# A change to a kernel

A Trainium2 kernel in raw Bass. Each change is traced through the code before it is run; then its result is given, and at the end why.

## The inputs

From the reference program:

~~~python
D_MODEL = 1024
BATCH = 1
SEQ = 256
DEPTH = 2
N_HEADS = 16
N_KV_GROUPS = 2
HEADS_PER_GROUP = N_HEADS // N_KV_GROUPS
HEAD_DIM = 64
N_KV_PARTS = 6
N_BRANCH = 3
L_CMP = 32
STRIDE_CMP = 16
L_SLC = 64
N_SEL = 16
WINDOW = 512
Q_CHUNK = 64
CONV_WIDTH = 31
FFN_HIDDEN = -(-(8 * D_MODEL) // (3 * 256)) * 256
EPS = 1e-6
NEG = -1e30
FORCE = 1e9
DEPTH_2 = 1
N_MEM = 256
D_MIX = D_MODEL
ML_HEADS = 4
ML_DH = D_MIX // 2 // ML_HEADS
ML_W = ML_HEADS * ML_DH
ML_CHUNK = 64
CONV_W = 4
FX_HEADS = 8
FX_DH = (D_MIX - ML_W) // FX_HEADS
FX_W = FX_HEADS * FX_DH
Q_BLOCK = 128
X_HEADS = 4
X_DH = D_MODEL // X_HEADS
D_FF = 4 * D_MODEL
IN_SIZES = (2 * ML_W, ML_W, ML_W, ML_HEADS, ML_HEADS, FX_W, FX_W, FX_W, FX_HEADS)
IN_COLS = 4 * ML_W + 2 * ML_HEADS + 3 * FX_W + FX_HEADS
_drawn_inputs = setup_inputs
def setup_inputs(seed=0):
    out = dict(first_inputs(seed))
    for name, value in second_inputs(seed + 1).items():
        if name != "x":
            out[name + "_2"] = value
    return out
def setup_inputs(seed=0):
    import zlib
    import numpy as np
    out = dict(_drawn_inputs(seed))
    spreads = {}
    factors = {'a_ln_b': 3.12,
     'cmp_pos_k': 8.0,
     'b_norm': 4.921,
     'ml_conv_b_2': 8.0,
     'ml_b_i_2': 64.0,
     'ml_b_f_2': 34.936,
     'fx_b_f_2': 26.168,
     'ln_x_2': 5.077,
     'ln_mem_2': 3.583}
    for name, (base, spread) in spreads.items():
        noise = np.random.default_rng([zlib.crc32(name.encode()), seed]).standard_normal(out[name].shape)
        drawn = base * np.exp(spread * noise) if base else spread * noise
        out[name] = __import__('jax').numpy.asarray(drawn.astype(out[name].dtype))
    for name, factor in factors.items():
        out[name] = (out[name] * factor).astype(out[name].dtype)
    return out
~~~

## The kernel

This version passes the check below. Parts that the changes do not touch are left out, as marked.

~~~python
from contextlib import ExitStack
import concourse.bass as bass
from concourse import mybir
F32 = mybir.dt.float32
F32R = mybir.dt.float32r
ACT = mybir.ActivationFunctionType
ALU = mybir.AluOpType
AX = mybir.AxisListType
P = 128
S, D = 256, 1024
TT = S // P
KT = D // P
EPS = 1e-6
NEG = -1e30
TAPS, TAPS2 = 31, 4
# ... lines 16 to 18 left out
HEADS, GROUPS, DH = 16, 2, 64
NCMP = 15
MLH, MLD = 4, 128
FXH = 8
XH = 4
# ... lines 24 to 30 stand in the diff
VECS = [("a_norm", 8), ("a_pw1_b", 16), ("a_dw_b", 8), ("a_ln_g", 8), ("a_ln_b", 8),
        ("kv_norm", 8), ("b_norm", 8), ("ffn_norm", 16), ("final_norm", 8), ("ln1_2", 8),
        ("ml_conv_b_2", 8), ("ln_x_2", 8), ("ln_mem_2", 8), ("ln2_2", 8)]
CONV, FFN0, NSA, FFN1, MID, IN2, MEM, CROSS, FF, LAST = range(10)
def build_kernel(nc, a, out):
    col, n = {}, 0
    for name, rows in VECS:
        col[name] = n
# ... lines 39 to 41 left out
    with ctx:
        def sb(name, shape, dt=F32):
            return ctx.enter_context(nc.sbuf_tensor(name, shape, dt))
        def halves(name, shape):
            return sb(name + "_hi", shape, F32R), sb(name + "_lo", shape, F32R)
        def sem(name):
            return ctx.enter_context(nc.semaphore(name))
        raw = [sb(f"raw{i}", [P, SLOT]) for i in range(RAWS)]
# ... lines 50 to 52 left out
        xn = halves("xn", [P, KT, S])
        ffa = halves("ffa", [P, 4, S])
        act = sb("act", [P, 7184])
        actf = act[:, :]
        PAD = TAPS - 1
# ... lines 58 to 64 left out
        ident = sb("ident", [P, P])
        ones = sb("ones", [P, P])
        mean_w = sb("mean_w", [P, P])
        vecT = sb("vecT", [P, P])
        tapT = sb("tapT", [P, KT, TAPS + TAPS2])
# ... lines 70 to 80 left out
        ptf = pt[:, :, :].rearrange("p a b -> p (a b)")
# ... lines 82 to 98 left out
        bank = [ctx.enter_context(nc.psum_tensor(f"bank{i}", [P, 512], F32)) for i in range(8)]
        def weights_of(i):
            return pt[:, i % 4, :] if i % 4 < 2 else scaled[:, i % 4 - 2, :]
        def scores_of(i):
            return soft[:, i % 4, :] if i % 4 < 3 else gain_row[:, 0:800]
        vecs = ptf[:, 0:P]
# ... lines 105 to 115 stand in the diff
        k2 = vf[:, 0:1024].rearrange("p (g b k) -> p g b k", g=GROUPS, b=2)
        vtok = vf[:, 1024:1536].rearrange("p (t b c) -> p t b c", t=TT, b=2)
        memk = actf[:, 0:2048].rearrange("p (f m) -> p f m", m=S)
        memv = actf[:, 2048:4096].rearrange("p (t c) -> p t c", t=TT)
        MLV = MLD + 1
        mlv = actf[:, 4096:4096 + TT * MLH * MLV].rearrange("p (t h c) -> p t h c", t=TT, c=MLV)
        mlo = actf[:, 5136:6160].rearrange("p (t c) -> p t c", t=TT)
        fxv = actf[:, 6160:7184].rearrange("p (t c) -> p t c", t=TT)
        row = scaled[0:FXH, :, :].rearrange("p a b -> p (a b)").rearrange("p (r t) -> p r t", t=S)
        memraw = actf[:, 0:2048].rearrange("p (t n) -> p t n", t=TT)
# ... lines 126 to 128 left out
        NSA_PIECES = [slice(256, 271), slice(0, 128), slice(128, 256),
                      slice(272, 287), slice(288, 544), slice(544, 800)]
        raw_loaded = [sem(f"raw_loaded{i}") for i in range(RAWS)]
# ... lines 132 to 139 left out
        small_loaded = sem("small_loaded")
        mem_loaded = sem("mem_loaded")
        gains_loaded = sem("gains_loaded")
        last_gain_loaded = sem("last_gain_loaded")
        xn_hi = sem("xn_hi")
# ... lines 145 to 150 stand in the diff
        o_hi = sem("o_hi")
        gates_copied = sem("gates_copied")
        out_stored = sem("out_stored")
        pool_step = sem("pool_step")
        consts_built = sem("consts_built")
# ... lines 156 to 162 left out
        xn_ready = sem("xn_ready")
        acc_done = sem("acc_done")
        out_ready = sem("out_ready")
        pre_turned = sem("pre_turned")
        pre_copied = sem("pre_copied")
# ... lines 168 to 175 stand in the diff
        squared = sem("squared")
        squares_summed = sem("squares_summed")
        halved = sem("halved")
        std_ready = sem("std_ready")
        normed = sem("normed")
# ... lines 181 to 307 left out
        def splitter(emit):
            at = [0]
# ... lines 310 to 329 left out
        def h_count(k, t):
            return TT * h_order.index(k) + t + 1
# ... lines 332 to 335 left out
        def tok(t):
            return slice(P * t, P * t + P)
        block = ctx.enter_context(nc.Block())
        vec_loads, tap_loads = [], []
        for name, rows in VECS:
            s = a[name]
            vec_loads.append((vecs[col[name]:col[name] + rows, :],
                              s.rearrange("(k p) -> k p", p=P) if len(s.shape) == 1 else
                              s.rearrange("a (k p) -> (a k) p", p=P)))
        tap_loads.append((taps[0:TAPS, :], a["a_dw_w"][0]))
        tap_loads.append((taps[TAPS:TAPS + TAPS2, :], a["ml_conv_w_2"][0]))
        for b, name in enumerate(("cmp_pos_k", "cmp_pos_v")):
            for g in range(2):
                tap_loads.append((pos[:, P * b + DH * g:P * b + DH * g + DH], a[name]))
        pool_loads, act_loads, sp_loads = vec_loads[0:3], vec_loads[3:9], vec_loads[9:]
        @block.sync
        def _(sp):
# ... lines 353 to 358 stand in the diff
                    if is_split[last]:
# ... lines 360 to 365 stand in the diff
                    for dst, src in sp_loads:
                        sp.dma_start(dst, src).then_inc(vecs_loaded_sp, 16)
                    for dst, src in tap_loads:
                        sp.dma_start(dst, src).then_inc(taps_loaded, 16)
            for t in range(TT):
                sp.wait_ge(out_ready, t + 1)
                sp.dma_start(out[0].rearrange("(t p) n -> p t n", p=P)[:, t, :],
                             scaled[:, t, :]).then_inc(out_stored, 16)
            sp.wait_ge(out_stored, 32)
        @block.gpsimd
        def _(pool):
            nc.gpsimd.memset(ident[:, :], 0.0).then_inc(pool_step, 1)
# ... lines 378 to 380 left out
            nc.gpsimd.affine_select(out=ident[:, :], in_=ident[:, :], compare_op=ALU.not_equal, fill=1.0,
                                    base=0, pattern=[[-1, P]], channel_multiplier=1).then_inc(consts_built, 1)
            for dst, src in pool_loads:
                pool.dma_start(dst, src).then_inc(vecs_loaded_pool, 16)
            def root(k):
                for t in range(TT):
                    c = TT * k + t
                    pool.wait_ge(ss_ready, c + 1)
                    nc.gpsimd.tensor_scalar(msq[:, c:c + 1], ssq[:, c:c + 1], EPS, None,
                                            ALU.add).then_inc(ms_ready, 1)
# ... lines 391 to 406 left out
            def mask(m, pattern, base, step):
                nc.gpsimd.affine_select(out=m, in_=m, compare_op=ALU.is_ge, fill=NEG, base=base,
                                        pattern=pattern, channel_multiplier=step).then_inc(consts_built, 1)
# ... lines 410 to 420 left out
            for i in range(HEADS):
                slope = 2.0 ** (-8.0 * (i + 1) / HEADS)
                nc.gpsimd.tensor_scalar(biases[:, i, 0:3 * P], dist8[:, :], slope, None, ALU.mult)
                nc.gpsimd.tensor_scalar(biases[:, i, 3 * P:3 * P + 32],
                                        dist8c[:, :, :].rearrange("p a b -> p (a b)"), slope, None,
                                        ALU.mult).then_inc(bias_built, 1)
            pool.wait_ge(h_ready, h_count(NSA, 0))
            nc.gpsimd.memset(ptf[:, 0:2 * 32 * 2 * NCMP], 0.0).then_inc(window_zero, 1)
# ... lines 429 to 431 left out
            nc.gpsimd.tensor_scalar(den[:, 4, :], den[:, 3, :], 1.0 / MLD, EPS, ALU.mult,
                                    ALU.add).then_inc(ml_ms, 1)
# ... lines 434 to 438 left out
        def _(sc):
            for dst, src in act_loads:
                sc.dma_start(dst, src).then_inc(vecs_loaded, 16)
            def split(c, m):
                sc.wait_ge(raw_loaded[c % RAWS], loads_through(c))
# ... lines 444 to 446 left out
                nc.scalar.activation(split_slot[m % SPLITS][0][:, 0:n], raw[c % RAWS][:, 0:n],
                                     ACT.Copy).then_inc(split_hi, 1)
            through = splitter(split)
            def squares(k, src, ready, together=False):
                idx = turning.index(k) if k in turning else None
                def diagonal(t):
# ... lines 453 to 455 left out
                    nc.scalar.activation(root_diag[:, t, :], ident[:, :], ACT.Copy,
                                         scale=rstd[:, TT * k + t:TT * k + t + 1]).then_inc(root_diag_ready, 1)
                for t in range(TT):
                    ready(t)
                    nc.scalar.activation(scaled[:, t, :], src[:, t, :], ACT.Square, scale=D ** -0.5,
# ... lines 461 to 469 left out
            def take_hi(k, which=0):
                name, off = gains[k][which]
                for n in range(4):
                    if which == 0:
                        sc.wait_ge(turned, 4 * turning.index(k) + n + 1)
                    for kt in (2 * n, 2 * n + 1):
                        g = col[name] + off + kt
                        x = nc.scalar.activation(xn[0][:, kt, :], bank[n][:, S * (kt % 2):S * (kt % 2) + S], ACT.Copy,
                                                 scale=vecT[:, g:g + 1])
                    x.then_inc(xn_hi, 1)
                if k in stage_before and which == 0:
                    through(last_before(k) + 3)
            sc.wait_ge(consts_built, 1)
            squares(CONV, h, lambda t: sc.wait_ge(x_loaded[t], 16), together=True)
# ... lines 484 to 497 stand in the diff
                if ft >= 4:
                    sc.wait_ge(glu_done, ft - 3)
# ... lines 500 to 509 stand in the diff
            sc.dma_start(pw2_row, a["a_pw2_b"]).then_inc(small_loaded, 16)
            sc.wait_ge(pads_zero, 1)
# ... lines 512 to 528 stand in the diff
                                     ACT.Square).then_inc(squared, 1)
            sc.wait_ge(stat_done, 2)
            nc.scalar.activation(softf[:, 0:S], bank[1][:, 0:S], ACT.Sqrt, bias=eps_col[:, :]).then_inc(std_ready, 1)
            for ft in range(KT):
                sc.wait_ge(normed, ft // 2 + 1)
                nc.scalar.activation(v[:, ft, :], v[:, ft, :], ACT.Silu,
                                     bias=vecT[:, col["a_ln_b"] + ft:col["a_ln_b"] + ft + 1],
                                     scale=vecT[:, col["a_ln_g"] + ft:col["a_ln_g"] + ft + 1]
                                     ).then_inc(silu_ready, 1)
            def ffn_act(which):
                stage = f"ffn{which}"
                for ft in range(FT):
                    through(chunk_of[stage + "_in"][ft] + 2)
                    n, b = UP0[stage] + ft, slice(S * (ft % 4), S * (ft % 4) + S)
                    sc.wait_ge(up_done, n + 1)
                    nc.scalar.activation(softf[:, b], bank[ft % 4][:, 0:S], ACT.Silu).then_inc(gate_act, 1)
                    sc.wait_ge(glu_done, n + 1)
                    if ft >= 4:
                        sc.wait_ge(*freed[chunk_of[stage + "_out"][ft // 2 - 2]])
                    nc.scalar.activation(ffa[0][:, ft % 4, :], ptf[:, b], ACT.Copy).then_inc(ffa_hi, 1)
# ... lines 549 to 553 left out
            def nsa_exp(i):
                s = scores_of(i)
                sc.wait_ge(shifted, i + 1)
                for n, piece in enumerate(NSA_PIECES):
                    x = nc.scalar.activation(s[:, piece], s[:, piece], ACT.Exp, scale=-1.0,
                                             bias=nmax[:, i % 2, n:n + 1], accum_out=rsum[:, i % 2, n:n + 1])
# ... lines 560 to 563 left out
            for half in range(2):
                nc.scalar.activation(k2[DH * half:DH * half + DH, 1, :, :].rearrange("p b k -> p (b k)"),
                                     bank[5][DH:P, :], ACT.Copy).then_inc(kv_act, 1)
# ... lines 567 to 573 left out
            for b in range(4):
# ... lines 575 to 578 left out
                nc.scalar.activation(qTf[:, 512 * b:512 * b + 512], bank[Q_BANK[b]][:, :],
                                     ACT.Copy).then_inc(q_ready, 1)
                if b == 0:
# ... lines 582 to 584 left out
                    nc.scalar.activation(vcmp[:, :], bank[7][0:NCMP, P:2 * P], ACT.Copy).then_inc(kv_act, 1)
            def nsa_evac(i):
# ... lines 587 to 591 left out
                nc.scalar.activation(dst[0:NCMP, 768 + P:1024], bank[5][0:NCMP, 384:512],
                                     ACT.Copy).then_inc(pt_act, 1)
            def out_hi(pv, dst, src):
                sc.wait_ge(pv_done, pv)
                nc.scalar.activation(dst, src, ACT.Copy).then_inc(o_hi, 1)
# ... lines 597 to 609 left out
            sc.dma_start(gain_row[:, :], a["final_norm"].rearrange("(a n) -> a n", a=1)
                         .broadcast_to([P, D])).then_inc(gains_loaded, 16)
# ... lines 612 to 616 left out
            sc.dma_start(gain_row[:, :], a["ln_f_2"].rearrange("(a n) -> a n", a=1)
                         .broadcast_to([P, D])).then_inc(last_gain_loaded, 16)
# ... lines 619 to 621 left out
            for b in range(4):
                through(chunk_of["ml_qk"][b] + 2)
                sc.wait_ge(in2_done, b + 1)
                nc.scalar.activation(u[:, 2 * b:2 * b + 2, PAD:PAD + S],
                                     bank[b][:, :].rearrange("p (f t) -> p f t", f=2),
                                     ACT.Copy).then_inc(in2_act, 1)
# ... lines 628 to 635 left out
            for b in range(4):
                through(chunk_of["fx_q"][0] + b + 2)
                sc.wait_ge(in2_done, 7 + b)
                nc.scalar.activation(qTf[:, 512 * b:512 * b + 512], bank[b][:, :], ACT.Copy).then_inc(in2_act, 1)
# ... lines 640 to 646 left out
            def memory_evac(b):
# ... lines 648 to 650 left out
                nc.scalar.activation(dst, bank[XKV_BANK[b]][:, :], ACT.Copy).then_inc(xkv_act, 1)
# ... lines 652 to 657 left out
            def mlstm_exp(i):
# ... lines 659 to 661 left out
                nc.scalar.activation(w[:, S:3 * P], w[:, S:3 * P], ACT.Exp,
                                     bias=rcol[:, 1, i:i + 1]).then_inc(ml_exp, 1)
# ... lines 664 to 672 left out
            def fx_exp(i):
# ... lines 674 to 677 left out
                nc.scalar.activation(s[:, P:3 * P], s[:, P:3 * P], ACT.Exp, scale=-1.0,
                                     bias=nmax[:, i % 2, 1:2],
                                     accum_out=rsum[:, i % 2, 1:2]).then_inc(exp_done, 1)
            def fx_evac(i):
# ... lines 682 to 687 left out
                nc.scalar.activation(pt[:, i % 2, 0:3 * P], bank[6 + i % 2][:, 0:3 * P],
                                     ACT.Copy).then_inc(pt_act, 1)
# ... lines 690 to 701 left out
            for t in range(TT):
                sc.wait_ge(ml_turned, t + 1)
                nc.scalar.activation(xn[0][:, 0:MLH, tok(t)], bank[4 + t][:, :].rearrange("p (h c) -> p h c", h=MLH),
                                     ACT.Copy).then_inc(o_hi, 1)
# ... lines 706 to 715 left out
            for b in range(4):
# ... lines 717 to 721 left out
                nc.scalar.activation(qTf[:, 512 * b:512 * b + 512], bank[b][:, :], ACT.Copy).then_inc(q_ready, 1)
            def x_evac(i):
# ... lines 724 to 727 left out
                nc.scalar.activation(pt[:, i % 2, 0:512], bank[6 + i % 2][:, :], ACT.Copy).then_inc(pt_act, 1)
# ... lines 729 to 739 left out
            for g in range(D_FF // S):
# ... lines 741 to 745 left out
                sc.wait_ge(glu_done, n + 1)
                if g >= 2:
                    sc.wait_ge(*freed[chunk_of["ff_out"][g - 2]])
                nc.scalar.activation(ffa[0][:, 2 * (g % 2):2 * (g % 2) + 2, :].rearrange("p f t -> p (f t)"),
                                     ptf[:, 512 * (g % 4):512 * (g % 4) + 512], ACT.Copy).then_inc(ffa_hi, 1)
            h_squares(LAST)
        @block.vector
        def _(ve):
            links = [0]
            def link(x):
                links[0] += 1
                x.then_inc(dve_link, 1)
                ve.wait_ge(dve_link, links[0])
            def less_hi(dst, src, hi):
                return nc.vector.tensor_tensor(dst, src, hi.bitcast(F32), ALU.subtract)
            def split(c, m):
                ve.wait_ge(split_hi, m + 1)
                n, (hi, lo) = used_cols[c], split_slot[m % SPLITS]
                less_hi(lo[:, 0:n], raw[c % RAWS][:, 0:n], hi[:, 0:n]).then_inc(split_lo, 1)
            through = splitter(split)
            def take(k, which=0):
                name, off = gains[k][which]
                for n in range(4):
                    ve.wait_ge(xn_hi, xn_before[k] + 4 * which + n + 1)
                    for kt in (2 * n, 2 * n + 1):
                        g = col[name] + off + kt
                        x = nc.vector.scalar_tensor_tensor(
                            out=xn[1][:, kt, :], in0=bank[n][:, S * (kt % 2):S * (kt % 2) + S],
                            scalar=vecT[:, g:g + 1], in1=xn[0][:, kt, :].bitcast(F32),
                            op0=ALU.mult, op1=ALU.subtract)
                    x.then_inc(xn_ready, 1)
            def add(k):
                last = last_before(k)
                through(last + 1)
                for n, (t, c) in enumerate(ends(k)):
                    if t and c == (0 if k in (NSA, MID, LAST) else 1):
                        through(last + 2)
                    ve.wait_ge(acc_done, 4 * residuals.index(k) + n + 1)
                    part = h[:, t, 512 * c:512 * c + 512]
                    x = nc.vector.tensor_tensor(part, part, bank[4 + 2 * t + c][:, :], ALU.add)
                    if c == 1:
# ... lines 787 to 792 stand in the diff
            through(0)
            take(CONV)
            def glu_pw1(ft):
                through(chunk_of["pw1"][ft] + 2)
                ve.wait_ge(gate_act, ft + 1)
                b = col["a_pw1_b"] + ft
                nc.vector.scalar_tensor_tensor(
                    out=u[:, ft, PAD:PAD + S], in0=bank[ft % 4][:, 0:S], scalar=vecT[:, b:b + 1],
                    in1=softf[:, S * (ft % 4):S * (ft % 4) + S], op0=ALU.add, op1=ALU.mult).then_inc(glu_done, 1)
            glu_pw1(0)
            ve.wait_ge(pre_turned, 2)
            nc.vector.tensor_copy(tapT[:, :, :].rearrange("p k c -> p (k c)"),
                                  bank[5][:, 0:KT * (TAPS + TAPS2)]).then_inc(pre_copied, 1)
            ve.wait_ge(pre_turned, 3)
# ... lines 807 to 842 stand in the diff
            for j in range(2):
                part = v[:, 4 * j:4 * j + 4, :]
                nc.vector.tensor_tensor(part, part, bank[0][:, 0:S].unsqueeze(1).broadcast_to([P, 4, S]),
                                        ALU.subtract).then_inc(centred, 1)
            for j in range(2):
                ve.wait_ge(squared, j + 1)
                x = nc.vector.tensor_tensor(actf[:, D * j:D * j + 512], actf[:, D * j:D * j + 512],
                                            actf[:, D * j + 512:D * j + D], ALU.add)
# ... lines 851 to 853 left out
            link(x)
            link(nc.vector.tensor_tensor(actf[:, 0:512], actf[:, 0:512], actf[:, D:D + 512], ALU.add))
            nc.vector.tensor_tensor(actf[:, 0:S], actf[:, 0:S], actf[:, S:2 * S], ALU.add).then_inc(squares_summed, 1)
            ve.wait_ge(std_ready, 1)
            link(nc.vector.reciprocal(softf[:, S:2 * S], softf[:, 0:S]))
            def normalise(g):
                part = v[:, 2 * g:2 * g + 2, :]
                nc.vector.tensor_tensor(part, part, softf[:, S:2 * S].unsqueeze(1).broadcast_to([P, 2, S]),
                                        ALU.mult).then_inc(normed, 1)
            def silu_halves(g):
                ve.wait_ge(silu_ready, 2 * g + 2)
                part = (slice(None), slice(2 * g, 2 * g + 2))
# ... lines 866 to 878 left out
            def glu(which):
                stage = f"ffn{which}"
                for ft in range(FT):
# ... lines 882 to 884 left out
                    nc.vector.tensor_tensor(ptf[:, b], bank[ft % 4][:, S:2 * S], softf[:, b],
                                            ALU.mult).then_inc(glu_done, 1)
                    ve.wait_ge(ffa_hi, FT * which + ft + 1)
                    less_hi(ffa[1][:, ft % 4, :], ptf[:, b], ffa[0][:, ft % 4, :]).then_inc(ffa_ready, 1)
# ... lines 889 to 893 left out
            for b in range(2):
                kv = bank[4][:, S * b:S * b + S].rearrange("p (n l) -> p l n", l=16)
                for part in range(2):
                    ls = slice(16 * part, 16 * part + 16)
                    for g in range(GROUPS):
                        half = slice(DH * g, DH * g + DH)
                        nc.vector.tensor_tensor(window[half, b, ls, g, :], kv[half, :, part:part + NCMP],
                                                posT[half, b, ls].unsqueeze(2).broadcast_to([DH, 16, NCMP]),
                                                ALU.add).then_inc(window_ready, 1)
# ... lines 903 to 917 left out
            def nsa_shift(i):
# ... lines 919 to 922 left out
                for n, piece in enumerate(NSA_PIECES):
                    t, branch = n // 3, n % 3
                    if branch == 0:
                        src, bias = bank[i % 2][:, piece], biases[:, i, 3 * P + 16 * t:3 * P + 16 * t + NCMP]
                    elif t == 0:
                        src, bias = bank[i % 2][:, piece], biases[:, i, 0:P]
                    else:
                        src, bias = bank[2 + i % 2][:, S * (branch - 1):S * branch], biases[:, i, P:3 * P]
                    x = nc.vector.tensor_tensor_reduce(out=scores_of(i)[:, piece], in0=src, in1=bias,
                                                       scale=-DH ** -0.5, scalar=3e38, op0=ALU.add, op1=ALU.min,
# ... lines 933 to 937 left out
            def nsa_coef(i):
                ve.wait_ge(inverse_ready, i + 1)
                nc.vector.tensor_tensor(coef[:, i % 2, :].rearrange("p (t n) -> p t n", t=TT),
                                        rcol[:, 0, 0:6].rearrange("p (t n) -> p t n", t=TT),
                                        gate_of[:, :, :, i], ALU.mult).then_inc(coef_ready, 1)
# ... lines 943 to 983 left out
            for t in range(TT):
                ve.wait_ge(rstd_ready, TT * MID + t + 1)
                nc.vector.scalar_tensor_tensor(out=h[:, t, :], in0=h[:, t, :],
                                               scalar=rstd[:, TT * MID + t:TT * MID + t + 1], in1=gain_row[:, :],
                                               op0=ALU.mult, op1=ALU.mult).then_inc(h_ready, 1)
# ... lines 989 to 991 left out
            for group in range(2):
                through(chunk_of["ml_qk"][2 * group + 1] + 2)
                ve.wait_ge(in2_act, 2 * group + 2)
                for j in range(TAPS2):
                    for f in range(4):
                        ft = 4 * group + f
                        src = u[:, ft, PAD - TAPS2 + 1 + j:PAD - TAPS2 + 1 + j + S]
                        tap = tapT[:, ft, TAPS + j:TAPS + j + 1]
# ... lines 1000 to 1033 left out
            nc.vector.scalar_tensor_tensor(out=row[:, 2:4, :], in0=row[:, 0:2, :], scalar=-1.0, in1=row[:, 0:2, :],
                                           op0=ALU.mult, op1=ALU.min).then_inc(rows_done, 1)
            through(chunk_of["xkv_k"][3])
            ve.wait_ge(act_link, 1)
            nc.vector.tensor_scalar(row[:, 4:6, :], row[:, 2:4, :], 1.0, None, ALU.add).then_inc(rows_done, 1)
# ... lines 1039 to 1053 left out
            nc.vector.scalar_tensor_tensor(out=row[:, 2, :], in0=row[:, 5, :], scalar=-1.0, in1=row[:, 6, :],
                                           op0=ALU.mult, op1=ALU.subtract).then_inc(rows_done, 1)
# ... lines 1056 to 1059 left out
            def ml_shifted(i):
# ... lines 1061 to 1064 left out
                nc.vector.tensor_tensor(w[:, S:3 * P], m[:, P:S], causalT[:, S:3 * P], ALU.add).then_inc(ml_shift, 1)
            def ml_weighed(i):
# ... lines 1067 to 1069 left out
                nc.vector.scalar_tensor_tensor(out=pt[:, i % 2, 0:3 * P], in0=bank[2 * (i % 2)][:, 0:3 * P],
                                               scalar=MLD ** -0.5, in1=soft[:, i % 2, 0:3 * P],
                                               op0=ALU.mult, op1=ALU.mult).then_inc(ml_weight, 1)
# ... lines 1073 to 1099 left out
            def fx_shift(i):
# ... lines 1101 to 1105 left out
                nc.vector.tensor_tensor_reduce(out=s[:, 0:P], in0=b[:, 0:P], in1=causal[:, 0:P],
                                               scale=-DH ** -0.5, scalar=3e38, op0=ALU.add, op1=ALU.min,
                                               accum_out=nmax[:, i % 2, 0:1])
                nc.vector.tensor_tensor_reduce(out=s[:, P:3 * P], in0=b[:, P:3 * P], in1=causal[:, P:3 * P],
                                               scale=-DH ** -0.5, scalar=3e38, op0=ALU.add, op1=ALU.min,
# ... lines 1111 to 1125 left out
            for i in range(FXH):
# ... lines 1127 to 1132 left out
                if i == 1:
                    ve.wait_ge(act_link, 4)
                    nc.vector.tensor_reduce(den[:, 3, :], mlsq, AX.X, ALU.add).then_inc(ml_sq, 1)
                if i == 4:
# ... lines 1137 to 1139 left out
                    for t in range(TT):
                        nc.vector.tensor_tensor(numv[:, t, :, 0:MLD], numv[:, t, :, 0:MLD],
                                                mlo[:, t, :].rearrange("p (h c) -> p h c", h=MLH),
                                                ALU.mult).then_inc(ml_out, 1)
# ... lines 1144 to 1150 left out
            def x_shift(i):
# ... lines 1152 to 1154 left out
                nc.vector.tensor_scalar(nmax[:, i % 2, 2:4], nmax[:, i % 2, 0:2], XSCALE, None,
                                        ALU.mult).then_inc(shifted, 1)
# ... lines 1157 to 1174 left out
            for g in range(D_FF // S):
# ... lines 1176 to 1178 left out
                nc.vector.scalar_tensor_tensor(out=ptf[:, b], in0=bank[g % 4][:, :], scalar=0.0,
                                               in1=softf[:, 512 * (g % 3):512 * (g % 3) + 512],
                                               op0=ALU.max, op1=ALU.mult).then_inc(glu_done, 1)
# ... lines 1182 to 1187 left out
            for t in range(TT):
                ve.wait_ge(rstd_ready, TT * LAST + t + 1)
                nc.vector.scalar_tensor_tensor(out=scaled[:, t, :], in0=h[:, t, :],
                                               scalar=rstd[:, TT * LAST + t:TT * LAST + t + 1], in1=gain_row[:, :],
                                               op0=ALU.mult, op1=ALU.mult).then_inc(out_ready, 1)
        @block.tensor
        def _(te):
            mm = nc.tensor.matmul
            turn_of = [0]
            def weights(stage, n, k, unsplit=False):
# ... lines 1198 to 1200 left out
                if not is_split[c]:
                    te.wait_ge(raw_loaded[c % RAWS], loads_through(c))
# ... lines 1203 to 1205 left out
            def used(c, x):
# ... lines 1207 to 1272 left out
            def down(stage, g, count, ready):
                c, w = weights(stage, g, 2)
                te.wait_ge(ffa_ready, ready)
                for t in range(TT):
                    for half in range(2):
                        for q in range(2):
                            kt = 2 * g + q
                            x = mm3(bank[4 + 2 * t + half][:, :], part(ffa, ALL, kt % 4, tok(t)),
                                    part(w, ALL, q, slice(512 * half, 512 * half + 512)),
# ... lines 1282 to 1284 left out
                if 2 * g + 2 < count:
                    used(c, x)
# ... lines 1287 to 1290 left out
            nc.tensor.transpose(bank[4][:, 0:P], vecs, ident[:, :]).then_inc(pre_turned, 1)
            turn(CONV)
            def turn_taps():
                te.wait_ge(taps_loaded, 16 * len(tap_loads))
                m = TAPS + TAPS2
                for k in range(KT):
                    x = nc.tensor.transpose(bank[5][:, m * k:m * k + m], taps[:, P * k:P * k + P], ident[0:m, 0:m])
                x.then_inc(pre_turned, 1)
# ... lines 1299 to 1329 stand in the diff
            mm(bank[1][:, 0:S], mean_w[:, :], actf[:, 0:S], start=True, stop=True).then_inc(stat_done, 1)
            te.wait_ge(small_loaded, 16 * 6)
            residual_product("pw2", bias=True, ready=lambda kt: (silu_lo, kt // 2 + 1))
            def ffn(k, which):
                stage = f"ffn{which}"
                turn(k)
                for g in range(FC + 1):
                    if g < FC:
                        for ft in (2 * g, 2 * g + 1):
                            feature_pair(stage + "_in", ft, ft % 4,
                                         (glu_done, UP0[stage] + ft - 3) if ft >= 4 else None,
# ... lines 1341 to 1347 left out
            c, w = weights("kv", 2, KT)
            for t in range(TT):
                x = tokens(bank[6][:, S * t:S * t + S], w, ALL, t)
            used(c, x)
# ... lines 1352 to 1410 left out
            def nsa_pv(p):
# ... lines 1412 to 1425 left out
                for e in range(2):
                    mm(dst[e], vcmp[:, d], w[e][0:NCMP, 768:1024], start=False, stop=True).then_inc(pv_done, 1)
# ... lines 1428 to 1470 left out
            def mlstm_score(i):
# ... lines 1472 to 1476 left out
                mm(s[:, S:3 * P], v[:, 4 + i, P:S], v[:, i, P:S], start=True, stop=True).then_inc(ml_score, 1)
            def mlstm_pv(i):
# ... lines 1479 to 1484 left out
                mm(dst[:, MLV:2 * MLV], p[:, S:3 * P], mlv[:, 1, i, :], start=False, stop=True).then_inc(ml_num, 1)
            te.wait_ge(xkv_act, 3)
            te.wait_ge(qk_ready, KT)
# ... lines 1488 to 1535 left out
            def fx_pv(i):
# ... lines 1537 to 1543 left out
                mm(dst[:, P:S], fxv[:, 1, d], pt[:, i % 2, S:3 * P], start=False, stop=True).then_inc(pv_done, 1)
# ... lines 1545 to 1587 left out
            def x_pv(i):
                te.wait_ge(pt_act, HEADS + FXH + i + 1)
                for half in range(2):
                    at = S * i + P * half
# ... lines 1592 to 1629 left out
~~~

## The check

Each version is built for the chip and then run in the instruction-level simulator with its race detector on. The run must end, and the outputs must be finite and agree with the reference within bounds. A version can fail by a data race, a semaphore race, a deadlock, NaN or inf, wrong values, a read of memory that it has not written, or a refusal by the build. The simulator fills memory that was never written with NaN and refuses most reads of bytes that still belong to an earlier tile.

## Change 1, to the kernel above

~~~diff
--- before.py
+++ after.py
@@ -24,7 +24,6 @@
 D_FF = 4 * D
 RAWS, SPLITS = 4, 3
 SLOT = 2048
-TAPG = 8
 XSCALE = (D // XH) ** -0.5
 Q_BANK = [0, 1, 4, 5]
 XKV_BANK = [0, 1, 2, 6, 4, 5, 4, 5]
@@ -105,11 +104,16 @@
         taps = vf[0:TAPS + TAPS2, 0:D]
         pos = ptf[0:32, 256:512]
         pw2_row = qT[0:1, 0:4, :].rearrange("p a b -> p (a b)")
-        CONV_DVE, SHARED, SHARED_TAPS = 4, 4, 28
-        pe_taps = {ft: list(range(SHARED_TAPS if ft == SHARED else 0, TAPS)) for ft in range(CONV_DVE, KT)}
-        groups = [(ft, js[i:i + TAPG]) for ft, js in pe_taps.items() for i in range(0, len(js), TAPG)]
-        NDIAG = 7
-        diag = actf[:, 0:NDIAG * TAPG * P].rearrange("p (g t c) -> p g t c", t=TAPG, c=P)
+        QUAD, NQ = 32, P // 32
+        ROUNDS, SPAN = 8, S + 28
+        CONV_DVE = [0, 1, 2]
+        CONV_PE = [3, 4, 5, 6, 7]
+        RING = 3
+        quad_u = actf[:, 0:RING * NQ * SPAN].rearrange("p (r a x) -> p r a x", a=NQ, x=SPAN)
+        at = RING * NQ * SPAN
+        quad_w = actf[:, at:at + RING * NQ * ROUNDS * QUAD].rearrange("p (r a j c) -> p r a j c", a=NQ, j=ROUNDS, c=QUAD)
+        quad_taps = ptf[:, 512:512 + NQ * KT * ROUNDS].rearrange("p (a f j) -> p a f j", a=NQ, f=KT)
+        quad_one = ptf[:, 768:768 + QUAD]
         window = ptf[:, 0:2 * 32 * 2 * NCMP].rearrange("p (b l g n) -> p b l g n", b=2, l=32, g=GROUPS)
         BIAS = 416
         biases = actf[:, 0:HEADS * BIAS].rearrange("p (h c) -> p h c", c=BIAS)
@@ -145,6 +149,11 @@
         ffa_hi = sem("ffa_hi")
         ffa_ready = sem("ffa_ready")
         conv_link = sem("conv_link")
+        quad_set = sem("quad_set")
+        quad_taps_turned = sem("quad_taps_turned")
+        quad_built = sem("quad_built")
+        quad_loaded = [sem(f"quad_loaded{i}") for i in range(RING)]
+        quad_done = sem("quad_done")
         conv_dve = sem("conv_dve")
         silu_hi = sem("silu_hi")
         silu_lo = sem("silu_lo")
@@ -168,8 +177,6 @@
         up_done = sem("up_done")
         gate_act = sem("gate_act")
         glu_done = sem("glu_done")
-        diag_built = sem("diag_built")
-        diag_used = sem("diag_used")
         conv_out = sem("conv_out")
         stat_done = sem("stat_done")
         centred = sem("centred")
@@ -353,6 +360,19 @@
             for t in range(TT):
                 sp.dma_start(h[:, t, :], a["x"][0].rearrange("(t p) n -> p t n", p=P)[:, t, :]
                              ).then_inc(x_loaded[t], 16)
+            def shift_copies(n):
+                ft, slot = CONV_PE[n], n % RING
+                sp.wait_ge(glu_done, ft + 1)
+                if n == 0:
+                    sp.wait_ge(quad_set, RING)
+                if n >= RING:
+                    sp.wait_ge(quad_done, n - RING + 1)
+                for g in range(NQ):
+                    w = SPAN - (g == NQ - 1)
+                    for q in range(NQ):
+                        sp.dma_start(quad_u[QUAD * g:QUAD * g + QUAD, slot, q, 0:w],
+                                     u[QUAD * q:QUAD * q + QUAD, ft, g:g + w]).then_inc(quad_loaded[slot], 16)
+            conv_at = {ft + RAWS + 1: n for n, ft in enumerate(CONV_PE)}
             for c, parts in enumerate(chunks):
                 if c >= RAWS:
                     last = c - RAWS
@@ -360,6 +380,8 @@
                         sp.wait_ge(*lo_count(last))
                     else:
                         sp.wait_ge(*freed[last])
+                if c in conv_at:
+                    shift_copies(conv_at[c])
                 for place, src in parts:
                     sp.dma_start(place(raw[c % RAWS]), src).then_inc(raw_loaded[c % RAWS], 16)
                 if c == 0:
@@ -484,14 +506,6 @@
             through(0)
             sc.wait_ge(pre_copied, 1)
             take_hi(CONV)
-            def diagonals(g):
-                ft, js = groups[g]
-                if g >= NDIAG:
-                    sc.wait_ge(diag_used, g - NDIAG + 1)
-                for q, j in enumerate(js):
-                    x = nc.scalar.activation(diag[:, g % NDIAG, q, :], ident[:, :], ACT.Copy,
-                                             scale=tapT[:, ft, j:j + 1])
-                x.then_inc(diag_built, 1)
             for ft in range(KT):
                 through(chunk_of["pw1"][ft] + 2)
                 sc.wait_ge(up_done, ft + 1)
@@ -500,10 +514,6 @@
                 nc.scalar.activation(softf[:, S * (ft % 4):S * (ft % 4) + S], bank[ft % 4][:, S:2 * S], ACT.Sigmoid,
                                      bias=vecT[:, col["a_pw1_b"] + 8 + ft:col["a_pw1_b"] + 9 + ft]
                                      ).then_inc(gate_act, 1)
-                if ft == 0:
-                    sc.wait_ge(pre_copied, 3)
-                if ft < NDIAG:
-                    diagonals(ft)
             through(chunk_of["pw2"][2])
             for b, name in enumerate(("phi_k_w2", "phi_v_w2")):
                 sc.dma_start(phi2[:, b, :], a[name]).then_inc(small_loaded, 16)
@@ -512,17 +522,11 @@
             for b, (name, m) in enumerate((("fx_b_f_2", FXH), ("ml_b_f_2", MLH), ("ml_b_i_2", MLH))):
                 sc.dma_start(gate_bias[0:m, b:b + 1], a[name].rearrange("a n -> n a")).then_inc(small_loaded, 16)
             sc.dma_start(gain_ml[:, :], a["ml_norm_2"].broadcast_to([P, MLH * MLD])).then_inc(gains_loaded, 16)
-            built = NDIAG
-            for ft in range(CONV_DVE, KT):
-                used = max(g for g in range(len(groups)) if groups[g][0] == ft) + 1
-                while built < min(used + NDIAG, len(groups)):
-                    diagonals(built)
-                    built += 1
-                if ft != SHARED:
-                    sc.wait_ge(diag_used, used)
-                    nc.scalar.activation(v[:, ft, :], bank[ft][:, 0:S], ACT.Identity,
-                                         bias=vecT[:, col["a_dw_b"] + ft:col["a_dw_b"] + ft + 1]
-                                         ).then_inc(conv_out, 1)
+            for n, ft in enumerate(CONV_PE):
+                sc.wait_ge(quad_done, n + 1)
+                nc.scalar.activation(v[:, ft, :], bank[4 + n % 4][:, 0:S], ACT.Identity,
+                                     bias=vecT[:, col["a_dw_b"] + ft:col["a_dw_b"] + ft + 1]
+                                     ).then_inc(conv_out, 1)
             for j in range(2):
                 sc.wait_ge(centred, j + 1)
                 nc.scalar.activation(actf[:, D * j:D * j + D], vf[:, D * j:D * j + D],
@@ -787,6 +791,8 @@
                         x.then_inc(h_ready, 1)
             nc.vector.memset(gate_bias[:, :], 0.0).then_inc(pads_zero, 1)
             nc.vector.memset(u[:, :, 0:PAD], 0.0).then_inc(pads_zero, 1)
+            for r in range(RING):
+                nc.vector.memset(quad_u[P - QUAD:P, r, :, SPAN - 1:SPAN], 0.0).then_inc(quad_set, 1)
             ve.wait_ge(pre_turned, 1)
             nc.vector.tensor_copy(vecT[:, :], bank[4][:, 0:P]).then_inc(pre_copied, 1)
             ve.wait_ge(pre_copied, 1)
@@ -807,36 +813,53 @@
             nc.vector.tensor_copy(posT[:, :, :].rearrange("p b l -> p (b l)"), bank[6][:, 0:64]).then_inc(pre_copied, 1)
             glu_pw1(1)
             ve.wait_ge(pre_copied, 3)
-            tasks = [lambda ft=ft: glu_pw1(ft) for ft in range(2, KT)]
+            for g in range(NQ):
+                q = slice(QUAD * g, QUAD * g + QUAD)
+                x = nc.vector.tensor_copy(quad_one[q, :], ident[q, q])
+            link(x)
+            ve.wait_ge(quad_taps_turned, 1)
+            link(nc.vector.tensor_copy(quad_taps[:, :, :, :].rearrange("p a f j -> p (a f j)"),
+                                       bank[7][:, 0:NQ * KT * ROUNDS]))
+            link(nc.vector.memset(quad_taps[P - QUAD:P, :, :, ROUNDS - 1:ROUNDS], 0.0))
+            def quad_weights(n):
+                if n >= RING:
+                    ve.wait_ge(quad_done, n - RING + 1)
+                shape = [P, NQ, ROUNDS, QUAD]
+                nc.vector.tensor_tensor(quad_w[:, n % RING, :, :, :],
+                                        quad_taps[:, :, CONV_PE[n], :].unsqueeze(3).broadcast_to(shape),
+                                        quad_one[:, :].unsqueeze(1).unsqueeze(1).broadcast_to(shape),
+                                        ALU.mult).then_inc(quad_built, 1)
+            tasks = []
+            for ft in range(2, KT):
+                tasks.append(lambda ft=ft: glu_pw1(ft))
+                if ft - 2 < len(CONV_PE):
+                    tasks.append(lambda n=ft - 2: quad_weights(n))
             tasks += [lambda j=j: through(chunk_of["pw2"][j]) for j in range(3)]
             ve.wait_ge(glu_done, 2)
             taps_done, tap_done = 0, {}
-            for fts in ((0, 1), (2, 3, SHARED)):
-                for j in range(TAPS):
-                    if j % 4 == 3 and tasks:
-                        tasks.pop(0)()
-                    if SHARED in fts and j == SHARED_TAPS:
-                        fts = fts[:-1]
-                    for f, ft in enumerate(fts):
-                        tap, dst, src = tapT[:, ft, j:j + 1], v[:, ft, :], u[:, ft, j:j + S]
-                        b = col["a_dw_b"] + ft
-                        if j == 0:
-                            ve.wait_ge(glu_done, ft + 1)
-                            x = nc.vector.tensor_scalar(dst, src, tap, vecT[:, b:b + 1], ALU.mult, ALU.add)
-                        else:
-                            ve.wait_ge(conv_link, tap_done[ft])
-                            x = nc.vector.scalar_tensor_tensor(out=dst, in0=src, scalar=tap, in1=dst,
-                                                               op0=ALU.mult, op1=ALU.add)
-                        if j == TAPS - 1:
-                            x.then_inc(conv_dve, 1)
-                        else:
-                            taps_done += 1
-                            tap_done[ft] = taps_done
-                            x.then_inc(conv_link, 1)
-            ve.wait_ge(diag_used, 1 + max(g for g in range(len(groups)) if groups[g][0] == SHARED))
-            ve.wait_ge(conv_link, tap_done[SHARED])
-            nc.vector.tensor_tensor(v[:, SHARED, :], v[:, SHARED, :], bank[SHARED][:, 0:S],
-                                    ALU.add).then_inc(conv_dve, 1)
+            late = 4
+            for step in range(TAPS + late):
+                if step % 2 == 1 and tasks:
+                    tasks.pop(0)()
+                for ft in CONV_DVE:
+                    j = step - (late if ft > 1 else 0)
+                    if not 0 <= j < TAPS:
+                        continue
+                    tap, dst, src = tapT[:, ft, j:j + 1], v[:, ft, :], u[:, ft, j:j + S]
+                    b = col["a_dw_b"] + ft
+                    if j == 0:
+                        ve.wait_ge(glu_done, ft + 1)
+                        x = nc.vector.tensor_scalar(dst, src, tap, vecT[:, b:b + 1], ALU.mult, ALU.add)
+                    else:
+                        ve.wait_ge(conv_link, tap_done[ft])
+                        x = nc.vector.scalar_tensor_tensor(out=dst, in0=src, scalar=tap, in1=dst,
+                                                           op0=ALU.mult, op1=ALU.add)
+                    if j == TAPS - 1:
+                        x.then_inc(conv_dve, 1)
+                    else:
+                        taps_done += 1
+                        tap_done[ft] = taps_done
+                        x.then_inc(conv_link, 1)
             for task in tasks:
                 task()
             ve.wait_ge(stat_done, 1)
@@ -1299,31 +1322,49 @@
                 for b in range(2):
                     x = nc.tensor.transpose(bank[6][:, 32 * b:32 * b + 32], pos[:, P * b:P * b + P], ident[0:32, 0:32])
                 x.then_inc(pre_turned, 1)
+            def turn_quads():
+                te.wait_ge(pre_copied, 2)
+                for q in range(NQ):
+                    for g in range(NQ):
+                        x = mm(bank[7][QUAD * g:QUAD * g + QUAD, KT * ROUNDS * q:KT * ROUNDS * q + KT * ROUNDS],
+                               ident[:, QUAD * q:QUAD * q + QUAD], tapT[:, :, g:g + 4 * ROUNDS:4],
+                               start=True, stop=True)
+                x.then_inc(quad_taps_turned, 1)
+            def conv(n):
+                slot = n % RING
+                te.wait_ge(quad_built, n + 1)
+                te.wait_ge(quad_loaded[slot], 16 * NQ * NQ * (n // RING + 1))
+                if n >= 4:
+                    te.wait_ge(conv_out, n - 3)
+                for j in range(ROUNDS):
+                    for q in range(NQ):
+                        x = mm(bank[4 + n % 4][QUAD * q:QUAD * q + QUAD, 0:S], quad_w[:, slot, q, j, :],
+                               quad_u[:, slot, q, 4 * j:4 * j + S], start=j == 0, stop=j == ROUNDS - 1)
+                x.then_inc(quad_done, 1)
             for ft in range(KT):
                 feature_pair("pw1", ft, ft % 4, (glu_done, ft - 3) if ft >= 4 else None,
                              xn_before[CONV] if ft == 0 else None)
                 if ft == 0:
                     turn_taps()
+                if ft == 1:
+                    turn_quads()
+                if ft == KT - 2:
+                    conv(0)
+            for n in range(1, len(CONV_PE)):
+                conv(n)
             def mean(ft, dst, src, stage):
                 x = mm(dst, mean_w[:, :], src, start=ft == 0, stop=ft == KT - 1)
                 if ft == KT - 1:
                     x.then_inc(stat_done, 1)
             te.wait_ge(pads_zero, 2)
             te.wait_ge(consts_built, 9)
-            for g, (ft, js) in enumerate(groups):
-                te.wait_ge(glu_done, ft + 1)
-                te.wait_ge(diag_built, g + 1)
-                for q, j in enumerate(js):
-                    x = mm(bank[ft][:, 0:S], diag[:, g % NDIAG, q, :], u[:, ft, j:j + S],
-                           start=j == pe_taps[ft][0], stop=j == TAPS - 1)
-                x.then_inc(diag_used, 1)
             te.wait_ge(glu_done, KT)
-            order = list(range(SHARED + 1, KT)) + list(range(SHARED + 1))
+            order = sorted(range(KT), key=lambda ft: (CONV_PE + CONV_DVE).index(ft))
             for n, ft in enumerate(order):
-                if ft > SHARED:
-                    te.wait_ge(conv_out, ft - SHARED)
+                if ft in CONV_PE:
+                    te.wait_ge(conv_out, CONV_PE.index(ft) + 1)
                 else:
-                    te.wait_ge(conv_dve, ft + 1)
+                    te.wait_ge(conv_dve, CONV_DVE.index(ft) + 1)
                 x = mm(bank[0][:, 0:S], mean_w[:, :], v[:, ft, :], start=n == 0, stop=n == KT - 1)
             x.then_inc(stat_done, 1)
             te.wait_ge(squares_summed, 1)
~~~

### Trace

1. Hunks in order.
 - Constants: `TAPG` goes.
 - Views: `diag` and `groups` go. `quad_u` and `quad_w` are laid in `actf`, `quad_taps` and `quad_one` in `ptf`. `CONV_DVE` = [0,1,2], `CONV_PE` = [3..7].
 - Semaphores: `quad_set`, `quad_taps_turned`, `quad_built`, `quad_loaded[3]`, `quad_done` arrive; `diag_built`, `diag_used` go.
 - Sync: `shift_copies(n)` runs at chunks 8 to 12, 16 SBUF-to-SBUF DMAs each.
 - Scalar: `diagonals` and its waits go; the evacuation reads `bank[4 + n % 4]`.
 - Vector: memsets of one column, `quad_one`, `quad_taps` from bank 7, `quad_weights(n)` tasks, a new tap loop.
 - Tensor: `turn_quads`, `conv(n)`, a new mean order.

2. Sizes. `quad_u` is 3·4·284 = 3408 columns and `quad_w` is 3·4·8·32 = 3072, so the end is 6480, inside 7184. `quad_taps` is 4·8·8 = 256 at 512:768 and `quad_one` is 768:800. The window view of `ptf` needs 1920 columns, so both fit. `vecs` (0:128) and `pos` (256:512) are disjoint from them.

3. Is the convolution arithmetic right? Partition 32g+c of `quad_u[.., q, x]` holds u[32q+c, ft, g+x]. Round j reads x from 4j to 4j+255, that is u at g+4j+t, which is tap 4j+g. `turn_quads` multiplies `ident[:, 32q:32q+32]` as stationary operand with `tapT[:, :, g:g+32:4]`. A matmul gives lhsT.T @ rhs, so row m is tapT[32q+m, f, g+4j]. It lands at partition 32g+m, column 64q+8f+j, matching `(a f j)`. For g = 3 the slice 3:35:4 has 8 entries and stays in 35. Its last entry, index 31, belongs to `ml_conv_w_2`; `quad_taps[P - QUAD:P, :, :, ROUNDS - 1:ROUNDS]` zeroes exactly that. The weight is tap times `quad_one[c, c']`, a diagonal 32×32. Output channel 32q+c' gets all 31 taps.

4. Is an unwritten byte read? Reads reach column 28+255 = 283. Copies for g = 0..2 have w = 284, source end g+284 ≤ 286, the width of u. For g = 3, w = 283 ends at 286, and column 283 of partitions 96..127 comes from the memset. Later copies into that slot do not touch it, so 0·0 holds in rounds n = 3 and 4 also.

5. Do the DMAs see the left pads of u? They wait `glu_done` ≥ ft+1 and, at n = 0, `quad_set` ≥ 3, with no `pads_zero` wait. The pad memset precedes the `quad_set` memsets on the Vector queue, a strict FIFO by the Trainium skill's page on PSUM. Those increments are attached to later Vector instructions, and `take` likewise has one increment cover two operations. The pads are ordered before the first copy.

6. Operand rules. `quad_weights` has shape [P,4,8,32]: three free dims, with zero steps only on inputs. The Trainium skill, on DVE scalar operands, names three 3-D patterns for tensor-tensor, and partitions are counted separately from dim 0. So it fits. Both inputs start at partition 0. The `quad_one` copies read and write the same start partition. Matmul outputs start at 0, 32, 64, 96 with 32 rows, the column tile positions. All are F32 and N is 64 or 256.

7. Accumulation. In `conv`, j is outer and q inner; `start=j == 0` fires for each q in its own quadrant. The Trainium skill's PSUM page limits what a start clears to bank × written quadrants, and says groups in different quadrants are independent. So q = 1's start leaves q = 0's bits alone. In `turn_quads` every product is single and its columns are disjoint; cleared bits do not hurt finished data.

8. Banks. Bank 7 is first written by `turn_quads`; no printed line uses it earlier. conv(3) rewrites it after `quad_built` ≥ 4, which follows the linked copy out of it. conv(0) uses bank 4, read for `vecT`, and conv(1) bank 5, read for `tapT`: `pre_copied` ≥ 2 closes both. conv(2) uses bank 6, read for `posT`: Vector passed `pre_copied` ≥ 3 before any `quad_built`. conv(4) uses bank 4 after `conv_out` ≥ 1. Mean bank 0 follows `glu_done` ≥ 8.

9. Vector setup. `ident` reaches Vector through `pre_turned`, which PE increments after using it. The copies end in `link(x)`, the tap copy is linked after `quad_taps_turned`, and the zeroing is linked before the first product. PE reaches `turn_quads` after pair 1, whose split chunk 1 was covered by `through(2)` in `glu_pw1(0)`. No cycle appears.

10. Task order: glu2, qw0, glu3, qw1, glu4, qw2, glu5, qw3, glu6, qw4, glu7, three throughs: 14 entries. Odd steps up to 33 give 17 pops. At step 4, ft = 2 needs `glu_done` 3; glu2 was popped at step 1. At step 34 ft = 2 does tap 30. `conv_dve` goes 1, 2, 3 in the order 0, 1, 2, and PE waits accordingly.

11. Can qw3 hang Vector? It waits `quad_done` 1, so conv(0), which follows pair 6. Pair 6 needs chunk 6's low half, given by glu4's `through(6)`, and `glu_done` 3. conv(0) needs `quad_loaded[0]` ≥ 256, issued at chunk 8 after `glu_done` 4 (glu3) and chunk 4's release (glu2). All are before qw3. qw4 waits `quad_done` 2: pair 7 needs chunk 7 (glu5's `through(7)`), and conv(1) needs the chunk 9 copies after `glu_done` 5. These are also earlier. This takes pw1 chunks as 0..7; the chunk list is left out, though `through(0)` before `take(CONV)` agrees.

12. Can Sync hang the loads? Chunk 11 waits `glu_done` 7: glu6 needs `through(8)`, and chunk 8 is already loaded. Its `quad_done` 1 is as in step 11. Chunk 12 waits `glu_done` 8: glu7 needs chunk 9, loaded. Its `quad_done` 2 is met. Scalar's `through(10)` before the evacuation loop needs chunk 10, issued before either slot wait, and chunk 7 freed by pair 7. So `conv_out` 1 comes and conv(4) runs.

13. Slot reuse and counts. Copies n = 3 write slot 0 after `quad_done` 1; qw3 rewrites `quad_w` slot 0 after the same. conv(3) waits 512 on `quad_loaded[0]`. The second 256 cannot start before conv(0) has passed its 256, so no wait mixes two sets. Inside a set only the full total is waited on.

14. Aliases. `taps` covers v[:, 0:4]; the `pre_turned` 2 wait on Vector orders ft 0..2, and Scalar's own wait on `quad_done` orders its write of v[:, 3]. Scalar's squares over `actf` 0:2048 follow `quad_done` 5 in its loop and `centred`. The pool's wait before `biases` is in left-out lines. Vector's later `ptf` writes come after its wait on `stat_done` 1, which PE raises after it has seen the completion of Vector's products through `quad_built`. The removed `pre_copied` 3 wait on Scalar guarded only `tapT` use, now gone.

15. Weighing: no fault was found. The riskiest new access is the DMA read of u with its pads, closed by `sp.wait_ge(quad_set, RING)` and `sp.wait_ge(glu_done, ft + 1)`. Next comes the Vector stall on `quad_done`, closed by conv(0) standing after `if ft == KT - 2`. What remains is the unseen chunk map, the pool's waits and the builder's view of 32-wide F32 column tiles. The forecast is a pass.

Verdict before the run: it passes the check (chance of passing: 85 in 100).

### Result

The version passed the check.

## Why change 1 passed

A near version deadlocked:

~~~text
DeadlockException: Deadlock detected!
simulate(): machine quiescent with 21 timeline(s) still parked — deadlock:
  core 0 I-2144: parked on SemWait { wait: SyncWait { sync_type: semaphore, id: 150, ant_name: Some("glu_done"), wait_mode: sem_ge_imm, wait_value: Some(3), wait_reg: None }, receive_overhead_ns: 7 }
  core 0 I-4024: parked on SemWait { wait: SyncWait { sync_type: semaphore, id: 105, ant_name: Some("split_lo"), wait_mode: sem_ge_imm, wait_value: Some(5), wait_reg: None }, receive_overhead_ns: 12 }
[cut]
~~~

From that version to this one:

~~~diff
--- before.py
+++ after.py
@@ -838,8 +838,12 @@
             ve.wait_ge(glu_done, 2)
             taps_done, tap_done = 0, {}
-            for j in range(TAPS):
-                if j % 2 == 1 and tasks:
+            late = 4
+            for step in range(TAPS + late):
+                if step % 2 == 1 and tasks:
                     tasks.pop(0)()
                 for ft in CONV_DVE:
+                    j = step - (late if ft > 1 else 0)
+                    if not 0 <= j < TAPS:
+                        continue
                     tap, dst, src = tapT[:, ft, j:j + 1], v[:, ft, :], u[:, ft, j:j + S]
                     b = col["a_dw_b"] + ft
~~~

The easiest place to break is the merged Vector tap loop. Before channel block ft starts, it runs `ve.wait_ge(glu_done, ft + 1)`, but Vector itself increments `glu_done`, through the `glu_pw1` entries of `tasks`. Only `glu_done` 2 is assured before the loop. In the near version ft = 2 started at j = 0 and waited for 3, while glu_pw1(2) was popped only at j = 1, behind that wait on the same queue.

The message fits. One instruction is parked on `glu_done` ≥ 3, likely this Vector wait, and another on `split_lo` ≥ 5, a count only Vector raises and now cannot.

With `late = 4`, `j = step - (late if ft > 1 else 0)` moves the first tap of ft = 2 to step 4. By then steps 1 and 3 have popped glu_pw1(2) and `quad_weights(0)`, so the count can reach 3. Block 2 still does tap 30 at step 34. The kernel before the change ran `(0, 1)` first and popped tasks at j % 4 == 3, so glu_pw1(2) came long before ft = 2.

The deciding rule comes from the code and the message: a wait on an in-order queue cannot be met by an increment that stands behind it on that queue.

The trace in hindsight. The forecast was right. Step 10 decided it: "At step 4, ft = 2 needs `glu_done` 3; glu2 was popped at step 1." The near run confirms that exact count as the place that breaks. Recounted: 14 tasks, 17 odd steps from 1 to 33, `quad_u` and `quad_w` ending at 6480. Step 10 misstates one number: the odd steps give 17 chances to pop, but `and tasks` stops after 14 pops, the last at step 27. Its conclusion is unaffected, and no other false step was found. Step 15 ranked the pad reads as riskiest, though step 10 held the tighter margin. Steps 11 and 12 rested on a chunk map that is left out, and step 14 left the pool's wait before `biases` open. The pass settles the slot waits, that pool order and the build's view of 32-wide F32 tiles for the checker; a chip was not run.

To carry over. When a loop that both waits on a count and pops the tasks raising it is merged or reordered, compare the step of each wait with the step at which the raising task is popped on that same engine.
